# A change to a kernel

A Trainium2 kernel in raw Bass. Each change is traced through the code before it is run; then its result is given, and at the end why.

## The inputs

From the reference program:

~~~python
D_MODEL = 1024
BATCH = 1
SEQ = 512
DEPTH = 2
N_GROUPS = 4
GROUP = D_MODEL // N_GROUPS
CHUNK = 64
HGRN_HEADS = 4
GLA_HEADS = 4
GLA_KEY = GROUP // (2 * GLA_HEADS)
GLA_GATE_RANK = 16
GLA_GATE_NORM = 16.0
RWKV_HEADS = 4
RWKV_HEAD = GROUP // RWKV_HEADS
RWKV_DECAY_RANK = 64
RWKV_A_RANK = 64
RWKV_V_RANK = 32
RWKV_GATE_RANK = 160
RWKV_LNX_EPS = 64e-5
RET_HEADS = 4
RET_KEY = GROUP // RET_HEADS
ROPE_BASE = 10000.0
HGRN_COLS = (GROUP, GROUP, GROUP, GROUP)
GLA_COLS = (GLA_HEADS * GLA_KEY, GLA_HEADS * GLA_KEY, GROUP, GLA_GATE_RANK, GROUP)
RWKV_COLS = (GROUP, GROUP, GROUP, RWKV_DECAY_RANK, RWKV_A_RANK, RWKV_GATE_RANK)
RET_COLS = (GROUP, GROUP, GROUP, GROUP)
MIXER_COLS = (sum(HGRN_COLS), sum(GLA_COLS), sum(RWKV_COLS), sum(RET_COLS))
IN_COLS = sum(MIXER_COLS)
FFN_DENSE = 2816
N_EXPERTS = 8
TOP_K = 2
FFN_EXPERT = 1408
N_DENSE = (DEPTH + 1) // 2
N_MOE = DEPTH // 2
DN_ALPHA = (2.0 * DEPTH) ** 0.25
DN_BETA = (8.0 * DEPTH) ** -0.25
DEPTH_2 = 1
def setup_inputs(seed=0):
    out = dict(first_inputs(seed))
    for name, value in second_inputs(seed + 1).items():
        if name != "x":
            out[name + "_2"] = value
    return out
def setup_inputs(seed=0):
    import zlib
    import numpy as np
    out = dict(_drawn_inputs(seed))
    spreads = {}
    factors = {'hgrn_lb_logits': 2.89,
     'hgrn_norm_g': 21.505,
     'gla_gate_b': 3.937,
     'gla_norm_g': 18.705,
     'rwkv_w2': 3.565,
     'rwkv_a0': 3.14,
     'rwkv_k_k': 8.0,
     'rwkv_k_a': 5.276,
     'rwkv_r_k': 4.347,
     'rwkv_lnx_g': 28.781,
     'rwkv_lnx_b': 8.0,
     'rwkv_v0': 61.192,
     'conv_b_2': 2.984,
     'b_rg_2': 40.306,
     'b_ig_2': 22.272,
     'sinks_2': 4.179,
     'ffn2_post_g_2': 3.734,
     'rwkv_v1': 8.0,
     'rwkv_v2': 8.0}
    for name, (base, spread) in spreads.items():
        noise = np.random.default_rng([zlib.crc32(name.encode()), seed]).standard_normal(out[name].shape)
        drawn = base * np.exp(spread * noise) if base else spread * noise
        out[name] = jnp.asarray(drawn.astype(out[name].dtype))
    for name, factor in factors.items():
        out[name] = (out[name] * factor).astype(out[name].dtype)
    return out
~~~

## The kernel

This version passes the check below. Parts that the changes do not touch are left out, as marked.

~~~python
import numpy as np
import concourse.bass as bass
from concourse import mybir
F32 = mybir.dt.float32
I32 = mybir.dt.int32
U32 = mybir.dt.uint32
ACT = mybir.ActivationFunctionType
ALU = mybir.AluOpType
AX = mybir.AxisListType
P = 128
SEQ = 512
D = 1024
TT = SEQ // P
DT = D // P
# ... lines 15 to 28 left out
HQ, HF, GQ, GK, RR, RK, RV, RWA, RG, RQ, RKK = 0, 2, 4, 5, 6, 8, 10, 12, 13, 15, 17
LOW = RG + 1
GLR_ROW = 32
two_tiles = lambda tile: [("F", tile, 0, 128), ("F", tile + 1, 128, 128)]
IN_PIECES = [[(1808, 256)], [(2064, 256)], [(2320, 256)], [(2576, 256)], [(2832, 32), (1536, 96)],
             [(0, 256)], [(256, 256)], [(1024, 256)], [(2864, 256)], [(3120, 256)],
             [(512, 512, 0)], [(512, 512, 4)], [(1280, 256, 0), (1552, 256, 0)], [(1280, 256, 4), (1552, 256, 4)], [(3376, 512, 0)], [(3376, 512, 4)]]
IN_UNITS = [two_tiles(RR), two_tiles(RK), two_tiles(RV), two_tiles(RWA), [("F", LOW, 0, 128)],
# ... lines 37 to 39 left out
PRAW, PSPL = 2, 3
# ... lines 41 to 48 left out
TOKW = 1536
# ... lines 50 to 60 left out
HT0 = TOK0 + TT * TOKW
# ... lines 62 to 114 left out
CF = {}
for _name, _n in (("ident", 128), ("headcol", 8), ("invf", 1), ("iota8", 8), ("token", TT)):
    CF[_name] = (sum(n for _, n in CF.values()), _n)
NCF = sum(n for _, n in CF.values())
# ... lines 119 to 129 left out
IN_RING = 2
# ... lines 131 to 138 left out
    def up(self, n=1, times=1):
        self.sent += n * times
        return self.sem, n
    def at(self, n):
        return self.sem, self.base + n
# ... lines 144 to 158 left out
    def sig(self, name):
        return self.k.sig(f"{self.name}_{name}")
class Early:
    def __init__(self, k, load, loaded, n, raw, split):
        self.k, self.nc, self.load, self.loaded, self.n, self.raw, self.split = k, k.nc, load, loaded, n, raw, split
    def sp_load(self):
        self.load(self.nc.sync)
    def act_round(self):
        nc = self.nc
        nc.scalar.wait_ge(*self.loaded.at(self.n))
        nc.scalar.activation(self.split[:, 0], self.raw, ACT.Copy).then_inc(*self.k.sig("early_rounded_part").up())
    def dve_rest(self, here=False):
        nc = self.nc
        if here:
            nc.vector.wait_ge(*self.k.sig("early_rounded_part").at(1))
        nc.vector.tensor_tensor(self.split[:, 1], self.raw, self.split[:, 0].bitcast(F32), ALU.subtract).then_inc(*self.k.sig("early_rest").up())
class HeadStart:
# ... lines 176 to 196 stand in the diff
    def norm(self, O, SQ, gate, out, eps, small, center=False, gain=None, add=None):
        self.O, self.SQ, self.gate, self.out, self.eps, self.gain, self.add, self.center = O, SQ, gate, out, eps, gain, add, center
        SM, N = self.k.SM, TT * NHEAD
# ... lines 200 to 207 left out
    def dve_centre(self):
# ... lines 209 to 212 left out
        nc.vector.tensor_tensor(self.o3, self.o3, self.per_head(self.mean), ALU.subtract).then_inc(*self.centred.up())
# ... lines 214 to 240 left out
class Linear(HeadNorm):
# ... lines 242 to 248 left out
        self.S = k.area(G_S, 2048)
        self.Z = [k.area(o, GROUP) for o in Z]
        self.turned, self.kt_ready, self.out_mm, self.o_ready, self.z_mm, self.z_ready, self.gate_ready = (self.sig(n) for n in (
            "keys_and_diagonal_products", "keys_and_diagonal_ready", "output_products", "outputs_ready", "state_products", "state_ready", "output_gate_ready"))
    def out_at(self, c):
        return self.k.bank(2 + c % 2, GROUP)
    def pe_turn(self):
        nc, PS = self.nc, self.k.PS
        self.keys_done(nc.tensor)
        for c in range(TT - 1):
            for j in range(self.T):
                o = G_PS + (c * self.T + j) * P
                mm = nc.tensor.transpose(PS[:, o:o + P], self.K[:, j * SEQ + c * P:j * SEQ + (c + 1) * P], self.k.cf("ident"))
        mm.then_inc(*self.turned.up())
# ... lines 263 to 320 left out
        self.l, self.q, self.K, self.D, self.op, self.before = l, q, key, D, op, before
# ... lines 322 to 333 left out
    def at(self, l):
        return G_PS + (l % 2) * 1024
# ... lines 336 to 401 left out
        block = self.D[l].rearrange("p (m u) -> p m u", u=2)
# ... lines 403 to 426 left out
        S = self.S.rearrange("p (n i) -> p n i", i=P)
# ... lines 428 to 452 left out
class Hgrn(Decay):
    def __init__(self, k, l, before):
# ... lines 455 to 458 left out
        at = [G_D + 1024 - (2048 >> i) for i in range(1, LEVELS)]
        D = [f] + [k.area(at[i], 512 >> i) for i in range(LEVELS - 1)] + [dec]
# ... lines 461 to 505 left out
class Gla(Decay):
    def __init__(self, k, l, before):
        super().__init__(k, "gla")
        at = [G_D + 1024 - (1024 >> i) for i in range(LEVELS + 1)]
        D = [k.area(at[i], 512 >> i) for i in range(LEVELS + 1)]
# ... lines 511 to 516 left out
        self.loaded, self.gate_mm, self.biased, self.softplus, self.gate_open = (self.sig(n) for n in (
            "w2_loaded", "gate_product", "gate_biased", "softplus_done", "gate_open"))
    def sp_load(self):
        self.nc.sync.dma_start(self.w2, self.k.ap["gla_gate_w2"][self.l]).then_inc(*self.loaded.up(16))
# ... lines 521 to 556 left out
class Retention(Linear):
# ... lines 558 to 567 left out
        self.loaded, self.swapped, self.cosines, self.rotated, self.mms, self.kd_ready, self.s_ready = (self.sig(n) for n in (
            "tables_loaded", "rotary_swapped", "cosine_parts_ready", "rotary_ready", "score_products", "decayed_keys_ready", "scores_ready"))
# ... lines 570 to 572 left out
    def sp_load(self):
        sp, k = self.nc.sync, self.k
        sp.dma_start(self.sn, k.rotary[0]).then_inc(*self.loaded.up(16))
        sp.dma_start(self.cs, k.rotary[1]).then_inc(*self.loaded.up(16))
        sp.dma_start(self.tab, k.ap["ret_c"]).then_inc(*self.loaded.up(16))
# ... lines 578 to 635 left out
class RwkvFront(Part):
# ... lines 637 to 655 left out
    def bank(self, b, n=HALF):
        return self.k.PS[:, R_PS + b * HALF:R_PS + b * HALF + n]
# ... lines 658 to 663 left out
    def beside(self, eng, p):
        nc, l = self.nc, self.l
        if (eng is nc.scalar or eng is nc.vector) and p in (4, 5) or eng is nc.tensor and p == 6:
# ... lines 667 to 714 left out
    def sp_load(self):
        sp, ap, l, n = self.nc.sync, self.k.ap, self.l, self.loaded
        sp.dma_start(self.w2a2[0:64, :], ap["rwkv_w2"][l]).then_inc(*n.up(16))
        sp.dma_start(self.w2a2[64:128, :], ap["rwkv_a2"][l]).then_inc(*n.up(16))
        if l > 0:
            sp.dma_start(self.v1, ap["rwkv_v1"][l - 1].rearrange("(a p) n -> p a n", p=P)).then_inc(*n.up(16))
            sp.dma_start(self.v2, ap["rwkv_v2"][l - 1]).then_inc(*n.up(16))
# ... lines 722 to 798 left out
                mm = nc.tensor.transpose(self.bank(2 + j)[:, c * P:(c + 1) * P], heads, self.k.cf("ident"))
# ... lines 800 to 867 left out
class Rwkv(HeadNorm):
# ... lines 869 to 879 left out
        self.tokens = [k.area(R_TOK + 1024 * i, TT, GROUP) for i in range(4)]
# ... lines 881 to 896 left out
    def bank(self, b, n=HALF):
        return self.k.PS[:, R_PS + b * HALF:R_PS + b * HALF + n]
# ... lines 899 to 905 left out
        sp, ap, l, n = self.nc.sync, self.k.ap, self.l, self.g2_loaded
# ... lines 907 to 919 left out
        a, b, _, _ = self.pairs[i]
# ... lines 921 to 932 left out
        _, _, out, m = self.pairs[i]
# ... lines 934 to 938 left out
    def pe_turn(self, i):
        nc = self.nc
        if i > 0:
            nc.tensor.wait_ge(*self.copied.at(i))
        for c in range(TT):
            for j in range(2):
                o = R_PS + 2 * HALF + c * GROUP + j * P
                mm = nc.tensor.transpose(self.k.PS[:, o:o + P], self.turns[i][:, j * SEQ + c * P:j * SEQ + (c + 1) * P], self.k.cf("ident"))
        mm.then_inc(*self.turned.up())
# ... lines 948 to 983 left out
                mm = nc.tensor.transpose(self.bank(h)[:, c * P:(c + 1) * P], self.U[:, h, c, :], self.k.cf("ident"))
# ... lines 985 to 1069 left out
        _, BT, KT, VT = self.tokens
# ... lines 1071 to 1137 left out
class Lru(Part):
# ... lines 1139 to 1156 left out
    def sp_load(self):
        sp = self.nc.sync
        sp.wait_ge(*self.zeroed.at(2))
        for w, name in ((self.Wr, "w_rg_2"), (self.Wi, "w_ig_2")):
            src = self.k.ap[name][0].rearrange("(j b) i o -> b i j o", b=2)
            for b in range(2):
                a = slice(b * HD, (b + 1) * HD)
                sp.dma_start(w[a, :, a], src[b]).then_inc(*self.loaded.up(16))
# ... lines 1165 to 1290 left out
class Attention(Part):
# ... lines 1292 to 1297 left out
        self.S = [k.area(14336 + 1024 * i, HG, 256) for i in range(2)]
# ... lines 1299 to 1302 left out
        (self.loaded, self.mms, self.p_in, self.p_out, self.turned, self.pt_ready, self.o_mm, self.o_ready, self.sq, self.var_ready, self.root, self.y_mm, self.hi, self.lo) = (
            self.sig(n) for n in (
                "tables_loaded", "score_products", "softmax_ready", "softmax_exped", "probabilities_turned", "probabilities_ready", "output_products", "outputs_ready",
                "squares_summed", "variance_ready", "root_ready", "outputs_turned", "outputs_hi_ready", "outputs_lo_ready"))
# ... lines 1307 to 1314 left out
    def sp_load(self):
        sp, ap = self.nc.sync, self.k.ap
        sp.dma_start(self.MA, ap["window"]).then_inc(*self.loaded.up(16))
        sp.dma_start(self.snk, ap["rows"][13, 0:QH].partition_broadcast(P)).then_inc(*self.loaded.up(16))
# ... lines 1319 to 1327 left out
    def pe_turn(self, u):
        nc = self.nc
        nc.tensor.wait_ge(*self.p_out.at(2 * u + 1))
        if u > 0:
            nc.tensor.wait_ge(*self.pt_ready.at(u))
        for h in range(self.HG):
            for b in range(self.w0(u) // P, 2):
                o = 6 * HALF + (2 * h + b) * P
                mm = nc.tensor.transpose(self.k.PS[:, o:o + P], self.S[u % 2][:, self.slot(h), b * P:(b + 1) * P], self.k.cf("ident"))
        mm.then_inc(*self.turned.up())
# ... lines 1338 to 1409 left out
                mm = nc.tensor.transpose(self.k.bank(4 + j)[:, t * P:(t + 1) * P], self.O[:, t, j * P:(j + 1) * P], self.k.cf("ident"))
# ... lines 1411 to 1432 left out
class RowTail(Part):
    behind = 1
    def __init__(self, k, rows, early=None, start=None):
        super().__init__(k, "tail")
        self.rows, self.early, self.start = rows, early, start
        self.gain, self.second = k.area(TAIL_ROW, D), k.area(TAIL_RAW, D)
# ... lines 1439 to 1441 left out
        self.hi, self.lo, self.done, self.added, self.normed, self.turned, self.parts, self.moved = (self.sig(n) for n in (
            "slices_hi_ready", "slices_lo_ready", "row_tile_products", "second_half_added", "rows_normed", "turned_to_feature", "feature_tile_split", "feature_tile_copied"))
# ... lines 1444 to 1454 left out
    def sp_second(self):
        sp = self.nc.sync
        sp.wait_ge(*self.hi.at(2))
        sp.wait_ge(*self.lo.at(2))
        sp.dma_start(self.second, self.rows[1].partition_broadcast(P)).then_inc(*self.second_in.up(16))
# ... lines 1460 to 1463 left out
    def dve_slice(self, j):
        dve = self.nc.vector
        dve.wait_ge(*self.hi.at(j + 1))
        dve.tensor_tensor(self.k.TSPL[:, j, 1, :], self.raw[:, j, :], self.k.TSPL[:, j, 0, :].bitcast(F32), ALU.subtract).then_inc(*self.lo.up())
# ... lines 1468 to 1479 left out
    def pe_turn(self, t):
        nc, KH = self.nc, DT // 2
        if t == 0:
            self.banks_free(nc.tensor)
        if t >= 2:
            nc.tensor.wait_ge(*self.moved.at(2 * (t - 1)))
        for b in range(2):
            nc.tensor.wait_ge(*self.normed.at(2 * t + b + 1))
            for k in range(KH):
# ... lines 1489 to 1498 stand in the diff
            nc.scalar.wait_ge(*self.turned.at(2 * t + b + 1))
            nc.scalar.activation(self.x(0, t, b), self.turn_bank(t, b).rearrange("p (k n) -> p k n", n=P), ACT.Copy).then_inc(*self.parts.up())
    def dve_rests(self, t):
        nc = self.nc
        for b in range(2):
            nc.vector.wait_ge(*self.parts.at(2 * t + b + 1))
            nc.vector.tensor_tensor(self.x(1, t, b), self.turn_bank(t, b).rearrange("p (k n) -> p k n", n=P), self.x(0, t, b).bitcast(F32), ALU.subtract).then_inc(*self.moved.up())
class LayerTail(RowTail):
    def __init__(self, k, rows, early, start=None):
# ... lines 1508 to 1512 left out
    def bank_free(self):
        return self.added.at(2)
# ... lines 1515 to 1517 left out
    def dve_tile(self, t):
        nc, s, H = self.nc, self.dve, self.k.H
# ... lines 1520 to 1524 left out
        nc.vector.tensor_tensor(y, y, self.k.bank(t), ALU.add).then_inc(*self.added.up())
        nc.vector.wait_ge(*self.added.at(t + 1))
# ... lines 1527 to 1535 left out
        if t > 0:
            self.dve_rests(t - 1)
    def dve_end(self):
        self.dve_rests(TT - 1)
# ... lines 1540 to 1548 left out
class RootTail(RowTail):
    behind = 2
    def __init__(self, k, rows, factor, early=None, junk=TAIL_RAW + 4 * HALF, start=None):
        super().__init__(k, rows, early, start)
        small = lambda i: k.area(TAIL_SMALL + TT * i, TT)
        self.first_sum, self.second_sum, self.r, self.new_first, self.new_second, self.r2 = (small(i) for i in range(6))
        self.scale, self.pre = 1.0 / (D * factor * factor), len(rows) > 1
        self.junk = [k.area(junk + i * HALF, HALF) for i in range(3)]
        self.first_sq, self.second_sq, self.var, self.root, self.added_up, self.new_sq, self.new_var, self.new_root, self.stored = (self.sig(n) for n in (
# ... lines 1558 to 1563 stand in the diff
        return x[:, t:t + 1]
    def half(self, x, b):
        return x[:, b * HALF:(b + 1) * HALF]
    def act_first(self, t):
# ... lines 1568 to 1577 left out
    def act_tile(self, t):
        nc, k = self.nc, self.k
        nc.scalar.wait_ge(*self.added.at(t + 1))
# ... lines 1581 to 1606 left out
    def dve_add(self, t):
        nc, y = self.nc, self.half(self.k.H[:, t, :], 1)
        nc.vector.wait_ge(*self.done.at(t + 1))
        nc.vector.tensor_tensor(y, y, self.k.bank(t), ALU.add).then_inc(*self.added.up())
# ... lines 1611 to 1618 left out
    def dve_pre_norm(self, t):
# ... lines 1620 to 1624 left out
        for b in range(2):
            nc.vector.scalar_tensor_tensor(self.half(self.k.H[:, t, :], b), self.half(self.k.X2[:, t, :], b), self.col(self.r2, t), self.half(self.second, b),
                                           ALU.mult, ALU.mult).then_inc(*self.normed.up())
    def dve_tile(self, t):
        nc, s, k = self.nc, self.dve, self.k
        y, bank, r = k.H[:, t, :], self.scratch(t), self.col(self.r, t)
        self.dve_add(t)
        if t > 0 and self.pre:
            self.dve_new_variance(t - 1)
        nc.vector.wait_ge(*self.added.at(t + 1))
# ... lines 1635 to 1637 left out
        if t > 0 and self.pre:
            self.dve_new_factor(t - 1)
        nc.vector.wait_ge(*self.root.at(t + 1))
        s.link(nc.vector.reciprocal(r, r))
# ... lines 1642 to 1650 stand in the diff
            last = TT - 1
            self.dve_new_variance(last)
            self.dve_new_factor(last)
            self.dve_pre_norm(last)
            for t in range(TT - 2, TT):
                self.dve_rests(t)
    def sp_store(self):
        sp = self.nc.sync
        for t in range(TT):
            for b in (range(2) if t == TT - 1 else (slice(0, 2),)):
                n = b + 1 if t == TT - 1 else 2
                cols = slice(b * HALF, (b + 1) * HALF) if t == TT - 1 else slice(0, D)
# ... lines 1663 to 1665 left out
class OutTail(RootTail):
    def __init__(self, k, rows, rl, ra, early, start):
        super().__init__(k, rows, 1.0, early, junk=SECOND_ROW + D, start=start)
        self.second, self.rl, self.ra = k.area(SECOND_ROW, D), rl, ra
# ... lines 1670 to 1672 left out
    def bank_free(self):
        return self.added.at(TT)
# ... lines 1675 to 1680 left out
    def sp_second(self):
        self.nc.sync.dma_start(self.second, self.rows[1].partition_broadcast(P)).then_inc(*self.second_in.up(16))
# ... lines 1683 to 1692 left out
    def dve_add(self, t):
# ... lines 1694 to 1696 left out
        nc.vector.scalar_tensor_tensor(y, self.other_bank(t), self.col(self.ra, t), y, ALU.mult, ALU.add).then_inc(*self.added.up())
class MixOut(Part):
    def __init__(self, k, w, row_g, row_b, mixers, early=None, ahead=None, router=None, start=None):
        super().__init__(k, "out")
        self.w, self.rows, self.early, self.ahead, self.router, self.start = w, (row_g, row_b), early, ahead, router, start
        self.R, self.L, self.H, self.E = self.mixers = mixers
# ... lines 1703 to 1708 left out
        self.loaded = [k.sig(f"w_piece_loaded{r}") for r in range(PRAW)]
        (self.hi, self.lo, self.turned, self.parts, self.moved, self.products, self.added, self.rows_in, self.var, self.root, self.normed) = (self.sig(n) for n in (
            "w_piece_hi_ready", "w_piece_lo_ready", "outputs_then_tiles_turned", "outputs_then_tiles_rounded", "outputs_then_tiles_split",
            "column_half_products", "column_half_added", "rows_loaded", "variance_ready", "root_ready", "rows_normed"))
        if router is not None:
            self.routed, self.router_in = k.sig("router_products"), k.sig("moe_router_loaded")
    GROUPS = (0, 3, 2, 1)
    last = TT - 1
    OWN = DT
    def split(self, m):
        return self.moved.at(2 * self.GROUPS.index(m) + 2)
    def group_bank(self, m, b):
        return self.k.bank((4 if m in (1, 2) else 6) + b)
    def sp_first_pieces(self):
        sp, k = self.nc.sync, self.k
# ... lines 1724 to 1728 left out
        sp, k = self.nc.sync, self.k
# ... lines 1730 to 1752 left out
                mm = nc.tensor.transpose(self.group_bank(m, b)[:, t * P:(t + 1) * P], self.Y[:, t, (2 * m + b) * P:(2 * m + b + 1) * P], self.k.cf("ident"))
# ... lines 1754 to 1761 left out
    def dve_group(self, m):
        nc, XR, n = self.nc, self.k.XR, 2 * self.GROUPS.index(m)
# ... lines 1764 to 1793 left out
    def pe_first_half(self):
# ... lines 1795 to 1805 left out
        nc.tensor.wait_ge(*self.split(3))
        for t in range(TT):
            self.pe_group_products(3, t)
        nc.tensor.wait_ge(*self.split(2))
# ... lines 1810 to 1813 left out
        nc.tensor.wait_ge(*self.split(1))
        for t in range(TT):
            self.pe_group_products(1, t).then_inc(*self.products.up())
    def pe_turn(self, t):
        nc, KH = self.nc, DT // 2
        if t == 0:
            nc.tensor.wait_ge(*self.added.at(TT))
        elif t >= 2:
            nc.tensor.wait_ge(*self.moved.at(self.OWN + 2 * (t - 1)))
        for b in range(2):
            nc.tensor.wait_ge(*self.normed.at(2 * t + b + 1))
            for k in range(KH):
                mm = nc.tensor.transpose(self.turn_bank(t, b)[:, k * P:(k + 1) * P], self.k.H[:, t, (b * KH + k) * P:(b * KH + k + 1) * P], self.k.cf("ident"))
            mm.then_inc(*self.turned.up())
    def turn_bank(self, t, b):
        return self.k.bank(2 * (t % 2) + b)
    def pe_route(self, t):
# ... lines 1831 to 1833 left out
        nc.tensor.wait_ge(*self.moved.at(self.OWN + 2 * t + 2))
# ... lines 1835 to 1837 left out
    def pe_second_half(self):
        router, last = self.router, self.last
        for t in range(TT):
# ... lines 1841 to 1845 left out
                    self.pe_route(t - 2)
            mm.then_inc(*self.products.up())
            if t > 0:
                self.pe_turn(t - 1)
# ... lines 1850 to 1857 stand in the diff
        nc, k, KH, rs = self.nc, self.k, DT // 2, self.rs
        for p in range(2, 4):
            self.act_piece(p)
        if self.early is not None:
            nc.scalar.wait_ge(*self.products.at(TT))
            self.early.act_round()
        for t in range(TT):
            nc.scalar.wait_ge(*self.var.at(t + 1))
            nc.scalar.activation(rs[:, t:t + 1], rs[:, t:t + 1], ACT.Sqrt).then_inc(*self.root.up())
            for b in range(2):
                bank = self.turn_bank(t, b).rearrange("p (k n) -> p k n", n=P)
                nc.scalar.wait_ge(*self.turned.at(self.OWN + 2 * t + b + 1))
                if self.router is None:
                    nc.scalar.activation(k.XR[:, 0, b * KH:(b + 1) * KH, t * P:(t + 1) * P], bank, ACT.Copy).then_inc(*self.parts.up())
                else:
                    nc.scalar.activation(k.HT[:, b * KH:(b + 1) * KH, t * P:(t + 1) * P], bank, ACT.Copy).then_inc(*self.moved.up())
    def dve_tile_rests(self, t):
        nc, k, KH = self.nc, self.k, DT // 2
        for b in range(2):
            nc.vector.wait_ge(*self.parts.at(self.OWN + 2 * t + b + 1))
            x = [k.XR[:, i, b * KH:(b + 1) * KH, t * P:(t + 1) * P] for i in range(2)]
            nc.vector.tensor_tensor(x[1], self.turn_bank(t, b).rearrange("p (k n) -> p k n", n=P), x[0].bitcast(F32), ALU.subtract).then_inc(*self.moved.up())
    def dve_first_half(self):
# ... lines 1881 to 1883 left out
        for t in range(TT):
            y = k.H[:, t, 0:HALF]
            nc.vector.wait_ge(*self.products.at(t + 1))
            nc.vector.scalar_tensor_tensor(y, y, ALPHA, k.bank(t), ALU.mult, ALU.add).then_inc(*self.added.up())
        for t in range(TT):
            nc.vector.wait_ge(*self.added.at(t + 1))
# ... lines 1890 to 1892 left out
    def dve_second_half(self):
        nc, k, s = self.nc, self.k, self.dve
        H, st, mv, rs = k.H, self.st, self.mv, self.rs
        nc.vector.wait_ge(*self.rows_in.at(32))
        for t in range(TT):
            y = H[:, t, HALF:D]
            nc.vector.wait_ge(*self.products.at(TT + t + 1))
            nc.vector.scalar_tensor_tensor(y, y, ALPHA, k.bank(4 + t), ALU.mult, ALU.add).then_inc(*self.added.up())
            nc.vector.wait_ge(*self.added.at(TT + t + 1))
# ... lines 1902 to 1918 left out
class Kernel:
    def __init__(self, nc, ap):
        self.nc, self.ap, self.counts, self.spare, self.made = nc, ap, {}, {}, 0
        self.rotary = nc.dram_tensor("rotary", (2, P, SEQ), F32, kind="Internal").ap()
        self.tokens = nc.dram_tensor("tokens", (SEQ, D), F32, kind="Internal").ap()
# ... lines 1924 to 1964 left out
    def sig(self, name):
        if name not in self.counts:
            if name not in self.spare and (self.made < MOST_SIGNALS or name.startswith(LASTING)):
                self.spare[name], self.made = Signal(self.nc, f"{name}_{self.made}"), self.made + 1
            self.counts[name] = self.spare.pop(name if name in self.spare else next(iter(self.spare)))
        return self.counts[name]
# ... lines 1971 to 1978 left out
    def cf(self, name):
        a, n = CF[name]
        return self.CF[:, a:a + n]
# ... lines 1982 to 1984 left out
    def bank(self, b, n=HALF):
        return self.PS[:, b * HALF:b * HALF + n]
    def first_units(self, gate, up, kind="ffn", n=2):
        def ahead(sp):
            for r in range(n):
                for u, w in enumerate((gate, up)):
                    sp.dma_start(self.GRAW[:, r, u * D:(u + 1) * D].rearrange("p (k f) -> p k f", k=DT),
                                 w[:, r * P:(r + 1) * P].rearrange("(k p) f -> p k f", p=P)).then_inc(*self.sig(f"{kind}_gate_up_loaded{r}").up(16))
# ... lines 1993 to 2002 left out
    def piece_start(self):
        return HeadStart(self, (0, 1), lambda u, s, d: self.WEARLY[:, s, d * PW + u * P:d * PW + (u + 1) * P])
    def early_piece(self, w, pieces):
        n = DT * sum(c for _, c in pieces[0])
        early = Early(self, lambda sp: self.load_piece(sp, w, pieces, EARLY_RAW, 0), self.sig("w_piece_loaded0"), 16 * len(pieces[0]),
                      self.area(EARLY_RAW, DT * PW)[:, 0:n], self.WEARLY[:, :, 0:n])
        early.second = lambda sp: self.load_piece(sp, w, pieces, HT0, 1)
        return early
    def stage_ffn(self, passes, gate_w, up_w, down_w, factor, make_tail, start=None):
        nc, H, XR, HID, TMP = self.nc, self.H, self.XR, self.HID, self.TMP
# ... lines 2013 to 2034 left out
        with nc.Block() as block:
# ... lines 2036 to 2175 left out
            def _(dve):
# ... lines 2177 to 2201 left out
                for i in range(passes):
                    for f in range(FU):
# ... lines 2204 to 2210 left out
                        nc.vector.tensor_tensor(HID[:, 1, f, :], TMP[:, f % 2, :], HID[:, 0, f, :].bitcast(F32), ALU.subtract).then_inc(*hid_lo.up())
# ... lines 2212 to 2231 left out
                if early is not None:
                    early.dve_rest(here=True)
# ... lines 2234 to 2243 left out
            a = a.rearrange("p (a b c) -> p a b c", b=dims[1], c=dims[2])
        return a
    def ft(self, i, n=1):
# ... lines 2247 to 2268 stand in the diff
        self.close()
    def stage_to_feature(self, src, dst, scale=None, split=None, ahead=None, early=None):
        nc, PS = self.nc, self.PS
        turned, moved, parts = self.sig("turned_to_feature"), self.sig("feature_tile_copied"), self.sig("feature_tile_split")
        ident = self.cf("ident")
        with nc.Block() as block:
            @block.sync
            def _(sp):
                if ahead is not None:
                    ahead(sp)
            @block.tensor
            def _(pe):
                for k in range(DT):
                    for t in range(TT):
                        mm = nc.tensor.transpose(PS[:, k * HALF + t * P:k * HALF + (t + 1) * P], src[:, t, k * P:(k + 1) * P], ident)
                    mm.then_inc(*turned.up())
            @block.scalar
            def _(act):
                for k in range(DT):
                    act.wait_ge(*turned.at(k + 1))
                    if split is not None:
                        nc.scalar.activation(split[:, 0, k, :], self.bank(k), ACT.Copy, scale=1.0 if scale is None else scale(k)).then_inc(*parts.up())
                    elif k % 2 == 0:
                        nc.scalar.activation(dst[:, k, :], self.bank(k), ACT.Copy, scale=1.0 if scale is None else scale(k)).then_inc(*moved.up())
            @block.vector
            def _(dve):
                if early is not None:
                    early.dve_rest()
                for k in range(DT):
                    if split is not None:
                        dve.wait_ge(*parts.at(k + 1))
                        nc.vector.scalar_tensor_tensor(split[:, 1, k, :], self.bank(k), 1.0 if scale is None else scale(k), split[:, 0, k, :].bitcast(F32),
                                                       ALU.mult, ALU.subtract).then_inc(*moved.up())
                    elif k % 2 == 1:
                        dve.wait_ge(*turned.at(k + 1))
                        if scale is None:
                            nc.vector.tensor_copy(dst[:, k, :], self.bank(k)).then_inc(*moved.up())
                        else:
                            nc.vector.tensor_scalar(dst[:, k, :], self.bank(k), scale(k), None, ALU.mult).then_inc(*moved.up())
# ... lines 2308 to 2314 left out
    def first_pieces(self, w, pieces, raw_at):
        return lambda sp: [self.load_piece(sp, w, pieces, raw_at, p) for p in range(PRAW)]
    def stage_stream(self, w, pieces, units, raw_at, copy_out, engines=2, row=None, shift=None, beside=None, ring=PSPL, banks=8, early=0, start=None):
        nc, XR = self.nc, self.XR
# ... lines 2319 to 2333 left out
        turn = lambda j: turns[j]
# ... lines 2335 to 2347 left out
        with nc.Block() as block:
# ... lines 2349 to 2362 left out
            def _(pe):
                for i, (p, u, t) in enumerate(flat):
# ... lines 2365 to 2376 left out
                    for k in range(0 if start is not None and p == 0 else nk):
                        if kind == "F":
                            out = self.bank(j % banks)[0:n, :]
                            trio = [(ws[0][:, k, :], XR[:, 0, k, :]), (ws[0][:, k, :], XR[:, 1, k, :]), (ws[1][:, k, :], XR[:, 0, k, :])]
                        else:
                            out = self.bank(j % banks, n)
                            xs = [XR[:, s, k0 + k, t * P:(t + 1) * P] for s in range(2)]
                            trio = [(xs[0], ws[0][:, k, :]), (xs[0], ws[1][:, k, :]), (xs[1], ws[0][:, k, :])]
# ... lines 2385 to 2394 left out
            def _(act):
                j = 0
                for p in range(len(pieces) + 1):
                    if early <= p < len(pieces):
                        act.wait_ge(*loaded[p % PRAW].at(dmas(p)))
                        if p >= ring:
                            act.wait_ge(*used.at(p - ring + 1))
                        nc.scalar.activation(place(p)[:, 0, 0:size[p]], raw[:, p % PRAW, 0:size[p]], ACT.Copy).then_inc(*hi.up())
                    while j < len(sums) and sums[j][0] < p:
                        if shifted[j]:
                            act.wait_ge(*done.at(j + 1))
                            out, _, own = shift(sums[j][1])
                            nc.scalar.activation(out, self.bank(j % banks), ACT.Copy, scale=own).then_inc(*scaled.up())
                        elif turn(j) == 0:
                            act.wait_ge(*done.at(j + 1))
                            copy_out(0, sums[j][1], sums[j][2], j).then_inc(*copied[0].up())
# ... lines 2411 to 2414 left out
            def _(dve):
                j = 0
                for p in range(len(pieces) + 1):
                    if early <= p < len(pieces):
                        split_waits(dve, p, hi)
                        nc.vector.tensor_tensor(place(p)[:, 1, 0:size[p]], raw[:, p % PRAW, 0:size[p]],
                                                place(p)[:, 0, 0:size[p]].bitcast(F32), ALU.subtract).then_inc(*lo.up())
                    while j < len(sums) and sums[j][0] < p:
                        if shifted[j]:
                            dve.wait_ge(*scaled.at(sum(shifted[:j + 1])))
                            out, before, _ = shift(sums[j][1])
                            nc.vector.scalar_tensor_tensor(out[:, 1:SEQ], self.bank(j % banks)[:, 0:SEQ - 1], before, out[:, 1:SEQ], ALU.mult, ALU.add).then_inc(*copied[1].up())
                        elif turn(j) == 1:
                            dve.wait_ge(*done.at(j + 1))
                            copy_out(1, sums[j][1], sums[j][2], j).then_inc(*copied[1].up())
                        j += 1
                    if beside is not None:
                        beside(dve, p)
            @block.gpsimd
            def _(pool):
                if beside is not None:
                    beside(pool, None)
        self.close()
    def project(self, w, pieces, units, row, ft, tok, l=None, beside=None, start=None):
        nc = self.nc
        banks = 8 if l is None else 4
        def copy_out(engine, u, t, j):
            kind, where, _, n = u
            b = j % banks
            out, src = (ft(where)[0:n, :], self.bank(b)[0:n, :]) if kind == "F" else (tok(where, n)[:, t, :], self.bank(b, n))
            return nc.vector.tensor_copy(out, src) if engine else nc.scalar.activation(out, src, ACT.Copy)
        def shift(u):
            i = u[1] - RR
# ... lines 2448 to 2454 stand in the diff
        pos = n1.bitcast(I32)
        loaded, step, angles, trig, stored = (self.sig(n) for n in ("positions_loaded", "dve_steps", "angles_ready", "sines_ready", "rotary_stored"))
        MAGIC = 12582912.0
# ... lines 2458 to 2460 left out
        def turn(dve, turn):
            s = Steps(dve, step)
            s.link(nc.vector.tensor_scalar(n1, ang, 1.0 / (2.0 * np.pi), turn, ALU.mult, ALU.add))
            s.link(nc.vector.tensor_scalar(n1, n1, MAGIC, None, ALU.add))
            s.link(nc.vector.tensor_scalar(n1, n1, MAGIC, None, ALU.subtract))
# ... lines 2466 to 2468 left out
            s.link(nc.vector.tensor_scalar(x, x, turn * 2.0 * np.pi, None, ALU.add))
            nc.vector.tensor_scalar(x, x, LIM, -LIM, ALU.min, ALU.max).then_inc(*angles.up())
        def beside(eng, p):
# ... lines 2472 to 2496 left out
    def row(self, i):
# ... lines 2498 to 2507 left out
            def _(sp):
                E.sp_load()
                L.sp_load()
                R.sp_gate_weights()
                sp.wait_ge(*R.g2_loaded.at(32))
                sp.wait_ge(*E.loaded.at(48))
                O.sp_first_pieces()
                O.sp_later()
# ... lines 2516 to 2787 left out
            def _(sp):
                sp.dma_start(G, row_g.partition_broadcast(P)).then_inc(*loaded.up(16))
                sp.dma_start(Bb, row_b.partition_broadcast(P)).then_inc(*loaded.up(16))
                if early is not None or ahead is not None:
                    sp.wait_ge(*loaded.at(32))
                if early is not None:
                    early.sp_load()
                if ahead is not None:
                    ahead(sp)
# ... lines 2797 to 2815 left out
            def _(act):
                act.wait_ge(*var_ready.at(1))
                nc.scalar.activation(rs, rs, ACT.Sqrt).then_inc(*root_ready.up())
                if early is not None:
                    early.act_round()
        self.close()
    def stage_router(self):
# ... lines 2823 to 2828 left out
        with nc.Block() as block:
            @block.sync
            def _(sp):
                sp.dma_start(self.tokens.rearrange("(t p) d -> p t d", p=P), self.H).then_inc(*rows.up(16))
                sp.wait_ge(*rows.at(16))
            @block.vector
            def _(dve):
# ... lines 2836 to 2838 left out
                nc.vector.tensor_tensor(lg, lg, bc(mx), ALU.subtract).then_inc(*centred.up())
# ... lines 2840 to 2852 left out
                iota = self.cf("iota8").unsqueeze(1).broadcast_to([P, TT, 8])
                for i, h in enumerate((hot, hot2)):
# ... lines 2855 to 2858 left out
            @block.scalar
            def _(act):
                act.wait_ge(*centred.at(1))
                nc.scalar.activation(pr, lg, ACT.Exp).then_inc(*exped.up())
# ... lines 2863 to 2870 stand in the diff
            def beside(eng, p):
# ... lines 2872 to 2878 stand in the diff
                dw = ap["ffn_w_down"][0].rearrange("(e f) d -> e f d", f=FPASS)
                early = self.early_unit(gw[0], uw[0])
                self.stage_mixers(l, ap["w_out"][l], rows[0], rows[1], early=early, start=self.unit_start((4, 5)))
                piece = self.early_piece(ap["w_in"][1], IN_PIECES)
                self.stage_ffn(2, lambda i: gw[i], lambda i: uw[i], lambda i: dw[i], ALPHA, lambda k: LayerTail(k, [rows[2], rows[3]], piece, self.piece_start()), self.unit_start((4, 5)))
            else:
                gwm, uwm, dwm = ap["moe_w_gate"][0], ap["moe_w_up"][0], ap["moe_w_down"][0]
                self.stage_mixers(l, ap["w_out"][l], rows[5], rows[6], ahead=self.first_units(gwm[0], uwm[0], "moe", FRING), router=ap["moe_router"][0])
                self.stage_router()
                self.stage_slots()
                self.stage_moe(lambda i, ahead=0: gwm[ahead:][i], lambda i, ahead=0: uwm[ahead:][i], lambda i: dwm[i])
# ... lines 2890 to 2902 left out
            def _(sp):
                sp.dma_start(self.IOTA, self.ap["slot_iota"].partition_broadcast(P)).then_inc(*iota_in.up(16))
                sp.wait_ge(*cleared.at(2))
                for i, x in enumerate(self.expert_rows):
                    sp.dma_start(x.rearrange("(e s) d -> e s d", s=ROWS_EACH)[:, ZERO_ROW, :], self.area(YMAIN0, 2, HALF)[0:N_EXPERTS, i, :]).then_inc(*stored[i].up(16))
                sp.wait_ge(*iota_in.at(16))
            @block.gpsimd
            def _(pool):
                pool.memset(self.area(YMAIN0, 2, HALF)[0:N_EXPERTS], 0.0).then_inc(*cleared.up())
                pool.memset(self.area(XR0 + D, D), 0.0).then_inc(*cleared.up())
            @block.scalar
            def _(act):
                for n in ("gate_up_hi_ready", "down_hi_ready", "silu_done", "hidden_hi_ready", "tokens_hi_ready", "main_rows_out", "tail_rests_moved"):
                    act.sem_inc(*self.sig("moe_" + n).up(8))
# ... lines 2917 to 2941 left out
            def _(pe):
                for n in ("gate_up_products", "down_products", "gathered"):
                    pe.sem_inc(*self.sig("moe_" + n).up(8))
                pe.wait_ge(*ready.at(1))
                flat = lambda x: x.rearrange("p t e -> p (t e)")
                nc.tensor.matmul(self.bank(0, 32), tri, flat(sel), start=True, stop=False)
                nc.tensor.matmul(self.bank(0, 32), ones, flat(selc), start=False, stop=True)
                nc.tensor.matmul(self.bank(1, 8), ones, tot, start=True, stop=True).then_inc(*mms.up())
        self.close()
    def stage_moe(self, gate_w, up_w, down_w):
# ... lines 2952 to 2992 left out
        with nc.Block() as block:
# ... lines 2994 to 3027 left out
            def _(pe):
                def gather():
                    ident = self.cf("ident")
# ... lines 3031 to 3104 left out
            def _(pool):
# ... lines 3106 to 3109 left out
                def find_places():
# ... lines 3111 to 3113 left out
                    split = lambda x: x.rearrange("p (i t) e -> p i t e", i=2)
# ... lines 3115 to 3332 left out
            def _(sp):
                sp.dma_start(self.PAR[:, 0:64], ap["par2"]).then_inc(*loaded.up(16))
                sp.wait_ge(*loaded.at(16))
            @block.vector
            def _(dve):
                nc.vector.tensor_copy(self.X2, self.H).then_inc(*copied.up())
# ... lines 3339 to 3366 left out
            def _(act):
                for t in range(TT):
                    nc.scalar.activation(H[:, t, :], X2[:, t, :], ACT.Square, accum_out=ss[:, t:t + 1]).then_inc(*sums.up())
                act.wait_ge(*var_ready.at(1))
                nc.scalar.activation(ss, ss, ACT.Sqrt).then_inc(*root_ready.up())
                act.wait_ge(*factor_ready.at(1))
                for t in (1, 3):
                    nc.scalar.activation(H[:, t, :], X2[:, t, :], ACT.Copy, scale=ss[:, t:t + 1]).then_inc(*normed.up())
            @block.vector
            def _(dve):
                s = Steps(dve, step)
                self.norm_factor(dve, s, ss, sums, var_ready, root_ready, 1)
                dve.sem_inc(*factor_ready.up())
                for t in (0, 2):
                    s(nc.vector.tensor_scalar(H[:, t, :], X2[:, t, :], ss[:, t:t + 1], None, ALU.mult))
# ... lines 3382 to 3389 left out
            def _(sp):
                A.sp_load()
                R.sp_load()
                sp.wait_ge(*R.conv.at(3))
                sp.wait_ge(*R.pool_conv.at(1))
                self.load_piece(sp, w, OUT_PIECES, FT0, 0)
                sp.wait_ge(*R.gated.at(1))
                self.load_piece(sp, w, OUT_PIECES, FT0, 1)
            @block.gpsimd
            def _(pool):
                R.pool_zero()
                R.pool_convolve(3)
                R.pool_inputs()
                R.pool_decay_squares()
# ... lines 3404 to 3478 left out
    def stage_out_two(self, w, rows, rl, ra, early, start):
        nc, XR, W = self.nc, self.XR, self.WOUT
# ... lines 3481 to 3485 left out
        with nc.Block() as block:
# ... lines 3487 to 3499 left out
            def _(pe):
                def products(p, t, out):
                    ws = [W[p % 3][:, s, :].rearrange("p (k c) -> p k c", k=KH) for s in range(2)]
                    for k in range(KH):
                        xs = [XR[:, s, (p % 2) * KH + k, t * P:(t + 1) * P] for s in range(2)]
                        for q, (a, b) in enumerate(((xs[0], ws[0]), (xs[0], ws[1]), (xs[1], ws[0]))):
                            mm = nc.tensor.matmul(out, a, b[:, k, :], start=k == 0 and q == 0, stop=k == KH - 1 and q == 2)
                    return mm
# ... lines 3508 to 3565 left out
    def block_two(self):
# ... lines 3567 to 3571 left out
        parts = self.gate_up_parts
# ... lines 3573 to 3585 left out
def shape_constants():
    ar = np.arange(P)
    j, i = ar[:, None], ar[None, :]
    cf = np.zeros((P, NCF), np.float32)
# ... lines 3590 to 3669 left out
~~~

## The check

Each version is built for the chip and then run in the instruction-level simulator with its race detector on. The run must end, and the outputs must be finite and agree with the reference within bounds. A version can fail by a data race, a semaphore race, a deadlock, NaN or inf, wrong values, a read of memory that it has not written, or a refusal by the build. The simulator fills memory that was never written with NaN and refuses most reads of bytes that still belong to an earlier tile. The race detector takes semaphore waits and drains, with what follows from them, as order. Queue order serves between TensorE's matmuls and transposes, except in the row-tile case below; on another engine it does not order a compute instruction's write after an earlier compute instruction's read, whatever the distance. It also counts as data races, when nothing orders them, two engines on one PSUM bank and 32-partition quadrant, reads included; two matmuls from different row tiles of one tiling mode into one bank and quadrant; and two Pool instructions in which different Q7 cores both read or both write the same 16 partitions, the cores being counted from each operand's start partition. A wait on an engine's compute instruction covers its earlier compute instructions. Most reads of SBUF or PSUM bytes last written under another tensor's name are refused, padding included.

## Change 1, to the kernel above

~~~diff
--- before.py
+++ after.py
@@ -176,21 +176,20 @@
     def __init__(self, k, banks, weights):
         self.k, self.nc, self.banks, self.weights = k, k.nc, banks, weights
         self.flip = int(banks[0] == 2)
-    def products(self, u, tokens, out=None):
-        k, out = self.k, self.k.bank(self.banks[u]) if out is None else out
-        for d in range(DT):
-            trio = ((0, 0), (0, 1), (1, 0))
-            for q, (i, j) in enumerate(trio):
+    def products(self, u, tokens, ds=range(DT)):
+        k, out = self.k, self.k.bank(self.banks[u])
+        for d in ds:
+            for q, (i, j) in enumerate(((0, 0), (0, 1), (1, 0))):
                 mm = self.nc.tensor.matmul(out[:, tokens], self.weights(u, i, d), k.XR[:, j, d, tokens], start=d == 0 and q == 0, stop=d == DT - 1 and q == 2)
         return mm
-    def pe_first_tokens(self, split, free):
+    def pe_ready(self, split, free):
         pe = self.nc.tensor
         pe.wait_ge(*self.k.sig("early_rounded_part").at(1))
         pe.wait_ge(*self.k.sig("early_rest").at(1))
         pe.wait_ge(*split)
         pe.wait_ge(*free)
-        for u in range(2):
-            self.products(u, slice(0, SEQ // 2))
+    def pe_first_tokens(self, u, ds=range(DT)):
+        self.products(u, slice(0, SEQ // 2), ds)
     def pe_last_tokens(self, u):
         return self.products(u, slice(SEQ // 2, SEQ))
 class HeadNorm(Part):
@@ -1489,10 +1488,12 @@
                 mm = nc.tensor.transpose(self.turn_bank(t, b)[:, k * P:(k + 1) * P], self.k.H[:, t, (b * KH + k) * P:(b * KH + k + 1) * P], self.k.cf("ident"))
             mm.then_inc(*self.turned.up())
     def pe_end(self):
-        for t in range(TT - self.behind, TT):
-            if t == TT - 1 and self.start is not None:
-                self.start.pe_first_tokens(self.moved.at(4), self.bank_free())
-            self.pe_turn(t)
+        start = self.start
+        start.pe_ready(self.moved.at(4), self.bank_free())
+        start.pe_first_tokens(0)
+        start.pe_first_tokens(1, range(0, DT // 2))
+        self.pe_turn(TT - 1)
+        start.pe_first_tokens(1, range(DT // 2, DT))
     def act_turned(self, t):
         nc = self.nc
         for b in range(2):
@@ -1558,6 +1559,13 @@
             "first_half_squares", "second_half_squares", "variance_ready", "root_ready", "residual_added", "new_squares", "new_variance_ready", "new_root_ready", "output_stored"))
     def banks_free(self, pe):
         pe.wait_ge(*self.first_sq.at(TT))
+    def pe_end(self):
+        start = self.start
+        start.pe_ready(self.moved.at(4), self.bank_free())
+        start.pe_first_tokens(0)
+        self.pe_turn(TT - 2)
+        self.pe_turn(TT - 1)
+        start.pe_first_tokens(1)
     def bank_free(self):
         return self.added_up.at(4)
     def col(self, x, t):
@@ -1642,9 +1650,11 @@
         for b, part in enumerate((self.half(y, 0), bank)):
             x = self.half(k.X2[:, t, :], b)
             nc.vector.scalar_tensor_tensor(x, part, r, x, ALU.mult, ALU.add).then_inc(*self.added_up.up())
+        if t == TT - 1 and self.pre:
+            self.dve_rests(t - 2)
         if t > 0 and self.pre:
             self.dve_pre_norm(t - 1)
-        if t > 1 and self.pre:
+        if 1 < t < TT - 1 and self.pre:
             self.dve_rests(t - 2)
     def dve_end(self):
         if self.pre:
@@ -1850,8 +1860,12 @@
         if router is not None:
             self.pe_route(last - 1)
         if self.start is not None:
-            self.start.pe_first_tokens(self.moved.at(self.OWN + 4), self.added.at(TT + 2))
+            self.start.pe_ready(self.moved.at(self.OWN + 4), self.added.at(TT + 2))
+            self.start.pe_first_tokens(0)
+            self.start.pe_first_tokens(1, range(0, DT // 2))
         self.pe_turn(last)
+        if self.start is not None:
+            self.start.pe_first_tokens(1, range(DT // 2, DT))
         if router is not None:
             self.pe_route(last)
     def act_second_half(self):
@@ -2247,22 +2261,57 @@
         return self.A[:, FT0 + i * SEQ:FT0 + (i + n) * SEQ]
     def tok(self, col, n=GROUP):
         return self.area(TOK0, TT, TOKW)[:, :, col:col + n]
-    def stage_load(self, ahead):
-        nc, ap = self.nc, self.ap
-        loaded = self.sig("inputs_loaded")
+    def stage_begin(self, early, start):
+        nc, ap, XR, H = self.nc, self.ap, self.XR, self.H
+        rows_in = [self.sig(f"x_rows_loaded{t}") for t in range(TT)]
+        const_in, loaded, turned, parts, moved = (self.sig(n) for n in ("identity_loaded", "inputs_loaded", "turned_to_feature", "feature_tile_split", "feature_tile_copied"))
+        bank = lambda t, b: self.bank(2 * t + b)
+        part = lambda i, t, b: XR[:, i, b * (DT // 2):(b + 1) * (DT // 2), t * P:(t + 1) * P]
+        tile = lambda t, b: bank(t, b).rearrange("p (k n) -> p k n", n=P)
         with nc.Block() as block:
             @block.sync
             def _(sp):
-                sp.dma_start(self.H, ap["x"][0].rearrange("(t p) d -> p t d", p=P)).then_inc(*loaded.up(16))
-                sp.dma_start(self.CF[:, :], ap["const_f"]).then_inc(*loaded.up(16))
+                sp.dma_start(self.CF[:, :], ap["const_f"]).then_inc(*const_in.up(16))
+                early.sp_load()
+                for t in range(TT):
+                    sp.dma_start(H[:, t, :], ap["x"][0, t * P:(t + 1) * P, :]).then_inc(*rows_in[t].up(16))
+                early.second(sp)
                 sp.dma_start(self.PAR[:, 0:2 * NPAR], ap["par"]).then_inc(*loaded.up(16))
                 sp.dma_start(self.MASK, ap["const_i"]).then_inc(*loaded.up(16))
                 sp.dma_start(self.B[:, NCI * P + 1024:NCI * P + 1536], ap["const_g"]).then_inc(*loaded.up(16))
-                ahead(sp)
-                sp.wait_ge(*loaded.at(80))
+                sp.wait_ge(*loaded.at(48))
+            @block.tensor
+            def _(pe):
+                def turn(t):
+                    pe.wait_ge(*rows_in[t].at(16))
+                    for b in range(2):
+                        for k in range(DT // 2):
+                            d = b * (DT // 2) + k
+                            mm = nc.tensor.transpose(bank(t, b)[:, k * P:(k + 1) * P], H[:, t, d * P:(d + 1) * P], self.cf("ident"))
+                        mm.then_inc(*turned.up())
+                pe.wait_ge(*const_in.at(16))
+                turn(0)
+                turn(1)
+                turn(2)
+                start.pe_ready(moved.at(4), moved.at(2))
+                start.pe_first_tokens(0)
+                turn(3)
+                start.pe_first_tokens(1)
+            @block.scalar
+            def _(act):
+                early.act_round()
+                for t in range(TT):
+                    for b in range(2):
+                        act.wait_ge(*turned.at(2 * t + b + 1))
+                        nc.scalar.activation(part(0, t, b), tile(t, b), ACT.Copy).then_inc(*parts.up())
             @block.vector
             def _(dve):
-                dve.wait_ge(*loaded.at(80))
+                early.dve_rest(here=True)
+                for t in range(TT):
+                    for b in range(2):
+                        dve.wait_ge(*parts.at(2 * t + b + 1))
+                        nc.vector.tensor_tensor(part(1, t, b), tile(t, b), part(0, t, b).bitcast(F32), ALU.subtract).then_inc(*moved.up())
+                dve.wait_ge(*loaded.at(48))
                 for l in range(2):
                     a = PAR["mu"][0] + l * NPAR
                     nc.vector.tensor_scalar(self.SM[:, OWN_MU + 9 * l:OWN_MU + 9 * l + 9], self.PAR[:, a:a + 9], -1.0, 1.0, ALU.mult, ALU.add).then_inc(*self.sig("dve_steps").up())
@@ -2448,7 +2497,7 @@
             if l is None or u[0] != "F" or not 0 <= i < 9:
                 return None
             return ft(u[1]), self.par(l, "mu", i), self.SM[:, OWN_MU + 9 * l + i:OWN_MU + 9 * l + i + 1]
-        self.stage_stream(w, pieces, units, HT0, copy_out, row=row, shift=shift, beside=beside, ring=PSPL if l is None else IN_RING, banks=banks, early=0 if l == 0 else 1, start=start)
+        self.stage_stream(w, pieces, units, HT0, copy_out, row=row, shift=shift, beside=beside, ring=PSPL if l is None else IN_RING, banks=banks, early=1, start=start)
     def rotary_beside(self):
         nc, ap = self.nc, self.ap
         ang, n1, x = (self.area(ROT0 + SEQ * i, SEQ) for i in range(3))
@@ -2863,8 +2912,7 @@
         self.close()
     def block_one(self):
         ap = self.ap
-        self.stage_load(self.first_pieces(ap["w_in"][0], IN_PIECES, HT0))
-        self.stage_to_feature(self.H, None, split=self.XR)
+        self.stage_begin(self.early_piece(ap["w_in"][0], IN_PIECES), self.piece_start())
         for l in range(2):
             rows = ap["rows"]
             front, rotary = RwkvFront(self, l), self.rotary_beside() if l == 0 else None
@@ -2872,7 +2920,7 @@
                 front.beside(eng, p)
                 if rotary is not None:
                     rotary(eng, p)
-            self.project(ap["w_in"][l], IN_PIECES, IN_UNITS, rows[l * 5 + 4], self.ft, self.tok, l=l, beside=beside, start=self.piece_start() if l > 0 else None)
+            self.project(ap["w_in"][l], IN_PIECES, IN_UNITS, rows[l * 5 + 4], self.ft, self.tok, l=l, beside=beside, start=self.piece_start())
             if l == 0:
                 split = lambda w: w.rearrange("d (e f) -> e d f", f=FPASS)
                 gw, uw = split(ap["ffn_w_gate"][0]), split(ap["ffn_w_up"][0])
~~~

### Trace

1. Hunks in order.
 - HeadStart: `products` loses `out`, gains `ds`; `pe_first_tokens` splits into `pe_ready` (waits) and `pe_first_tokens(u, ds)`.
 - RowTail.pe_end: unit 0, half of unit 1, turn of tile 3, other half of unit 1.
 - RootTail: own `pe_end`, first tokens before the turn of tile 2; DVE's `dve_rests(1)` moves ahead of `dve_pre_norm(2)` in tile 3.
 - MixOut: the same split around `pe_turn(last)`.
 - `stage_begin` replaces `stage_load` and `stage_to_feature`: H, CF, XR, PSUM banks 0 to 7, five new signals.
 - `project`: `early=1` always; block_one passes `piece_start()` for l = 0 too.

2. HeadStart: does splitting the depth keep one accumulation group? With `ds=range(0,4)` the first matmul has `start` true at d=0, q=0 only; with `range(4,8)` `start` is never true and `stop` comes at d=7, q=2. The sum is the same 24 matmuls. Between the halves, `first_mm` matmuls or transposes into that bank would clear its bits, since the Trainium skill's PSUM page makes the zero region the whole 2 KiB bank. The intervening `pe_turn` must therefore use other banks; steps 3 and 4 look at that. Later `pe_last_tokens` restarts the bank for columns 256 to 511, but by then columns 0 to 255 are complete and only bits are cleared. A printed caller passing `out` does not exist; left-out callers are not visible.

3. MixOut: `turn_bank(3, b)` is `bank(2 * (3 % 2) + b)`, banks 2 and 3. The start is `unit_start((4, 5))`. The open group in bank 5 is untouched. Freedom of banks 4 and 5: `added.at(TT + 2)` comes after DVE's reads of `k.bank(4 + t)` for t = 0, 1. Input: `moved.at(OWN + 4)` gives tiles 0 and 1, tokens 0 to 255. The waits are the same as before and sit at the same place, before `pe_turn(last)`. With a router, `start` is None and both new blocks are guarded.

4. LayerTail with banks (0, 1): `turn_bank` of RowTail is left out. The earlier order wrote banks 0 and 1, then ran `pe_turn(3)`, and the results had to survive into the next stage; a turn fills 512 columns of each of its banks, so tile 3's banks cannot be 0 or 1. ACT and DVE reading tile 3's banks while PE finishes bank 1 are thus on other banks. The waits keep their position relative to `pe_turn(TT - 1)`. The missing None test matters only for a tail that calls `pe_end` without a start; LayerTail always receives `self.piece_start()`, and OutTail takes one as a required argument.

5. RootTail: does the earlier placement of the waits close a cycle? PE now needs `moved.at(4)` before `pe_turn(2)`. Moved 1 and 2 come from `dve_rests(0)` in dve_tile(2), moved 3 and 4 from `dve_rests(1)` in dve_tile(3). That needs `parts.at(4)`, hence `turned.at(4)`, hence `pe_turn(1)`, which needs `normed.at(4)` from `dve_pre_norm(1)` in dve_tile(2). With `behind = 2`, the old `pe_end` began at tile 2, so `pe_turn(1)` precedes it. No link goes through `pe_turn(2)` or `dve_pre_norm(2)`. `pe_turn(2)` then waits `moved.at(2)` and `normed.at(6)`; `dve_pre_norm(2)` follows `dve_rests(1)` on DVE and waits for nothing from PE in the lines shown. `pe_turn(3)` waits `moved.at(4)`, and `normed.at(8)` from dve_end.

6. Still RootTail: `early_rest` and `early_rounded_part` are now needed before `pe_turn(2)`. In the old order they preceded `pe_turn(3)`, so DVE's part had to stand before dve_end's `for t in range(TT - 2, TT)` finished with tile 3. As that loop is one block, the part lies before dve_end and nothing there needs tile 2's turn. ACT's place for `act_round` is in left-out lines; only a position between `act_turned(2)` and `act_turned(3)` would hang.

7. RootTail's banks: does PE write a start bank still read by DVE or ACT? `OutTail.bank_free` is only `added.at(TT)`, which fires early in dve_tile(3), while `scratch(3)` is used afterwards. Formerly `normed.at(6)` in `pe_turn(2)` hid this. Now `moved.at(4)` does: `self.dve_rests(t - 2)` stands after the two `added_up` instructions, the second of which reads `bank`, and a wait on a DVE instruction covers its earlier ones. ACT's reads behind `root.at(4)` are waited for by DVE earlier in the same tile. The turns of tiles 2 and 3: the old first tokens waited only for moved 4, so tile 2's banks were already being read beside them and must be others. Moving the rests is what keeps the order.

8. dve_tile count: t = 2 meets `1 < t < TT - 1` and does rests(0); t = 3 does rests(1) once; dve_end does 2 and 3. Eight increments of `moved`, in order.

9. `stage_begin`, PE: `turn(t)` fills banks 2t and 2t + 1; t = 0 banks 0, 1; t = 2 banks 4, 5; t = 3 banks 6, 7. CF is read after `const_in.at(16)`, each H tile after its own signal at 16. One DMA per signal, so no other increment can fill the count. `start.pe_ready(moved.at(4), moved.at(2))` gives XR tokens 0 to 255, both parts and all eight depths, and banks 0 to 3 read by DVE; ACT's reads come before through `parts`. The products go to banks 0 and 1 while ACT and DVE read 4 to 7. `turn(3)` needs no free bank.

10. `stage_begin`, ACT and DVE: ACT waits for the piece, rounds it, then copies eight half tiles. DVE waits `early_rounded_part`, subtracts, then waits `parts.at(2t + b + 1)` before reading the same bank, so ACT and DVE never share a bank. Each reads one PSUM operand. Shapes: `part` and `tile` are [128, 4, 128]. Trips: t = 0 b = 0 waits parts 1, t = 1 b = 1 waits 4, last waits 8. No cycle: PE needs DVE for `early_rest`, which DVE issues first, and for moved 4, whose turns are issued first.

11. DMA counts: `loaded` now has PAR, MASK and const_g, three times 16 = 48, matching both waits. x and const_f have their own signals and PE consumes them, so later users of H and CF are ordered through the stage end. `early.second` is not waited for here, as the stream stage's `loaded[p % PRAW].at(dmas(p))` takes it: slot 0 received 16 from piece 0, slot 1 16 from piece 1.

12. `project` at l = 0: with `early=1` ACT and DVE skip piece 0, and PE's `range(0 if start is not None and p == 0 else nk)` skips its products, as at l = 1. Its units are `two_tiles(RR)`, sums j = 0 and 1, banks 0 and 1, which match `piece_start`. Pieces 1 onwards use raw slots at HT0. One thing that differs from l = 1 is the rotary work at ROT0 in this stage; it must miss WEARLY, which still feeds `pe_last_tokens`. The layout of ROT0, EARLY_RAW and WEARLY is left out, so this stays unproven either way.

13. Signals: five new names are made first, bounded by MOST_SIGNALS; beyond it, `self.spare.pop` reuses with a base. No failure is visible.

14. Weighing: no printed line yields a fault. The riskiest access is OutTail's products into its start banks before tile 2's turn, for which PE waits `moved.at(4)` and `added.at(TT)`. What remains is the unseen overlap of ROT0 with WEARLY, and ACT's place for `act_round`. The forecast is that the version will pass.

Verdict before the run: it passes the check (chance of passing: 84 in 100).

### Result

The version passed the check. It also gave the right result on a Trainium2 chip.

## Why change 1 passed

A near version failed with a data race:

~~~text
PsumBankConflict: PSUM bank conflict (core 0): Activation READ(psum) and the earlier PE WRITE(psum) both use PSUM bank 4, partitions 0-31, and nothing orders them: the earlier instruction is PE instruction #3501 and engine Activation is only synchronized with PE instructions through #3493.
Prior Instruction I-5530 :  PE Matmult out=[dt.float32@psum_set+2432:[[4096, 128], [1, 128]]] in=[dt.float32@const_sb_51_set:[[149, 128], [1, 128]], dt.float32@h_tok_49_set+2432:[[4096, 128], [1, 128]]] start_tensor_calc=True stop_tensor_calc=True is_transpose=True tile_size=(128, 128) tile_position=(0, 0)  update:S[hgrn_state_ready_70]++1
[cut]
~~~

From that version to this one:

~~~diff
--- before.py
+++ after.py
@@ -1490,5 +1490,4 @@
     def pe_end(self):
         start = self.start
-        self.pe_turn(TT - 2)
         start.pe_ready(self.moved.at(4), self.bank_free())
         start.pe_first_tokens(0)
~~~

The rewritten `RowTail.pe_end` replaces `range(TT - self.behind, TT)` with fixed calls. `LayerTail` inherits `behind = 1`, so the old loop was `range(3, 4)`: tile 2 was already turned before `pe_end`. The new body holds one turn, `self.pe_turn(TT - 1)`, so each tile is turned once. `RootTail`, with `behind = 2`, gets its own body with both turns.

The near version kept `self.pe_turn(TT - 2)` in the shared body. The message's PE write has source offset 2432 = 2 * 1024 + 3 * 128, which is tile 2, depth 3. Its PSUM offset 2432 = 4 * 512 + 384 is the last quarter of bank 4. Activation is ordered only through #3493, eight instructions before #3501; `pe_turn` issues eight transposes, so #3493 is likely the same transpose of the first turn. The reader is likely `act_turned(2)`, released by `turned.at(5)`. The repeat waits only on `moved.at(2)` and `normed` 5 and 6, all met already; nothing waits for tile 2's readers. The cut message does not print the read.

The deciding rule, two engines on one bank and quadrant without order, comes from the check and message; the PSUM page says such a collision raises an error on trn2. The near version on a chip: not run.

The trace in hindsight. The forecast was right. One sentence of step 7 is false: "Moving the rests is what keeps the order." Before the move, `self.dve_rests(t - 2)` stood after `self.dve_pre_norm(t - 1)`, which also follows the two `added_up` instructions, so `moved.at(4)` covered them either way; the move only puts it ahead of `dve_pre_norm(2)`. Step 4 came nearest to the deciding place but closed it on bank numbers and wait positions; it never counted that `behind = 1` leaves `pe_end` only tile 3, the count the near version gets wrong. Step 5 made that count for `RootTail` alone. Step 7's reading of `self.dve_rests(t - 2)` placed after `added_up` agrees with the printed lines, though which bank `scratch(3)` is stays unprinted. Steps 4, 6 and 12 rested on left-out lines: tile 3's banks, the place of `act_round`, and ROT0 against WEARLY. The pass shows no hang and no fault from that overlap in this build."}

To carry over. When a loop over the remaining tiles in a shared method is replaced by fixed calls, evaluate its bounds for each subclass and count that every tile is turned exactly once; a repeated turn meets only waits already satisfied and rewrites a bank still being read.
